# A change to a kernel

A Trainium2 kernel in raw Bass. Each change is traced through the code before it is run; then its result is given, and at the end why.

## The inputs

From the reference program:

~~~python
D_MODEL = 1024
BATCH = 1
SEQ = 1024
DEPTH = 2
GRID_W = 64
Q_BLOCK = 128
HEAD_DIM = 64
EPS = 1e-6
ROPE_THETA = 10000.0
A_HEADS = 8
A_KV_HEADS = 2
A_GROUPS = A_HEADS // A_KV_HEADS
A_Q = A_HEADS * HEAD_DIM
A_KV = A_KV_HEADS * HEAD_DIM
A_OUT = A_Q
B_HEADS = 8
B_NOPE = 64
B_ROPE = 32
B_V = 64
B_Q_LORA = 256
B_KV_LORA = 128
B_OUT = B_HEADS * B_V
C_HEADS = 16
C_KV_HEADS = 4
C_GROUPS = C_HEADS // C_KV_HEADS
C_Q = C_HEADS * HEAD_DIM
C_KV = C_KV_HEADS * HEAD_DIM
WINDOW = 128
EVEN_IN = A_Q + 2 * A_KV + A_OUT + B_Q_LORA + B_KV_LORA + B_ROPE + B_OUT
EVEN_MIX = A_OUT + B_OUT
ODD_IN = C_Q + 2 * C_KV + C_Q
ODD_MIX = C_Q
N_EVEN = (DEPTH + 1) // 2
N_ODD = DEPTH // 2
DEPTH_2 = 1
CHUNK = 64
D_MIX = D_MODEL
D_LRU = D_MIX // 2
LRU_BLOCKS = 8
LRU_BLOCK = D_LRU // LRU_BLOCKS
CONV_WIDTH = 4
LRU_C = 8.0
GLA_HEADS = 4
GLA_DV = (D_MIX - D_LRU) // GLA_HEADS
GLA_DK = GLA_DV // 2
GLA_K = GLA_HEADS * GLA_DK
GLA_V = GLA_HEADS * GLA_DV
GATE_RANK = 16
GATE_TAU = 16.0
def setup_inputs(seed=0):
    out = dict(first_inputs(seed))
    for name, value in second_inputs(seed + 1).items():
        if name != "x":
            out[name + "_2"] = value
    return out
def setup_inputs(seed=0):
    import zlib
    import numpy as np
    out = dict(_drawn_inputs(seed))
    spreads = {}
    factors = {'norm_w': 8.0,
     'a_q_norm': 8.0,
     'a_k_norm': 8.0,
     'b_q_lora_norm': 8.0,
     'b_kv_lora_norm': 8.0,
     'c_sink': 8.0,
     'norm1_2': 2.899,
     'lru_ba_2': 36.326,
     'lru_bi_2': 32.542,
     'gla_b_alpha_2': 8.0,
     'gla_norm_2': 6.818,
     'norm2_2': 4.29,
     'final_norm_2': 7.767,
     'conv_b_2': 3.217}
    for name, (base, spread) in spreads.items():
        noise = np.random.default_rng([zlib.crc32(name.encode()), seed]).standard_normal(out[name].shape)
        drawn = base * np.exp(spread * noise) if base else spread * noise
        out[name] = __import__('jax').numpy.asarray(drawn.astype(out[name].dtype))
    for name, factor in factors.items():
        out[name] = (out[name] * factor).astype(out[name].dtype)
    return out
~~~

## The kernel

This version passes the check below. Parts that the changes do not touch are left out, as marked.

~~~python
from contextlib import ExitStack
import numpy as np
import concourse.bass as bass
from concourse import mybir
F32 = mybir.dt.float32
F32R = mybir.dt.float32r
ALU = mybir.AluOpType
ACT = mybir.ActivationFunctionType
AX_X = mybir.AxisListType.X
P = 128
SEQ = 1024
DM = 1024
TT = SEQ // P
DT = DM // P
HALF = 512
HD = 64
EPS = 1e-6
GRID_W = 64
# ... lines 19 to 26 left out
D_FF = 2816
# ... lines 28 to 33 left out
def shape_constants():
# ... lines 35 to 43 left out
    row, col = tok // GRID_W, tok % GRID_W
# ... lines 45 to 47 left out
    at = angles(tok, B_ROPE)
# ... lines 49 to 56 left out
    at, where = 0, {}
# ... lines 58 to 61 left out
class Signal:
    def __init__(self, sem, known):
        self.sem, self.known, self.n, self.values = sem, known, 0, {}
    def up(self, *key, by=1):
        self.n += by
        self.values[key] = self.n
        return self.sem, by
    def landed(self, *key):
        return self.up(*key, by=16)
    def at(self, *key):
        return self.sem, (1 if self.known is None else self.known[key])
# ... lines 73 to 79 left out
    def up(self, *key):
        return self.chain.up(self.name, *key)
    def at(self, *key):
        return self.chain.at(self.name, *key)
def rows(i, n=P):
    return slice(i * n, (i + 1) * n)
def halves(h):
    return slice(h * HALF, (h + 1) * HALF)
def build(nc, d, where, known):
    pe, act, dve, pool, sp = nc.tensor, nc.scalar, nc.vector, nc.gpsimd, nc.sync
# ... lines 90 to 95 left out
    def place(name, kb, shape, dt=F32):
        return nc.alloc_sbuf_tensor_at(name, shape, dt, offset=BASE + int(kb * 1024))
# ... lines 98 to 100 left out
    ps = ctx.enter_context(nc.psum_tensor("ps", [P, 8, HALF], F32))
    def pair(b, r=slice(0, P)):
        return ps[r, b:b + 2, :].rearrange("p b n -> p (b n)")
# ... lines 104 to 124 left out
    SQX = place("SQX", 35, [P, 3, SEQ])
    MIX = place("MIX", 79.5, [P, DT, SEQ])
# ... lines 127 to 135 left out
    FIRST = Stage(X, SQX, HH, HL)
    LAST = Stage(place("XF", 143.5, [P, DT, SEQ]), place("SQF", 67.25, [P, 3, SEQ]), None, None)
# ... lines 138 to 156 left out
    w_high, w_low, w_used = signal("w_high"), signal("w_low"), signal("w_used")
    ev_act, ev_dve = signal("ev_act"), signal("ev_dve")
# ... lines 159 to 179 left out
    def pe_feature(t, k, high, low):
        s, w = t % 2, tiles[t]
        _, wh, wl = places(t)
        if k == 0:
            pe.wait_ge(*w_low.at(t))
            if t >= 2:
                pe.wait_ge(*evicted(t - 2))
        both = WH[:, s, 0:w.kt, 0:w.out]
        terms = ((both, high), (both, low)) if w.stacked else ((wh, high), (wh, low), (wl, high))
        for n, (wt, x) in enumerate(terms):
            for h in range(2):
                last = pe.matmul(ps[0:w.out, 2 * s + h, :], wt[:, k, :], x[:, k, halves(h)],
                                 start=(k == 0 and n == 0), stop=(k == w.kt - 1 and n == len(terms) - 1))
        if k == w.kt - 1:
            last.then_inc(*w_used.up(t))
        return last
    def pe_tile(t, high, low, made=None, beside=None):
        for k in range(tiles[t].kt):
            if made:
                pe.wait_ge(*made(k))
            pe_feature(t, k, high, low)
            if beside:
                beside(k)
# ... lines 203 to 253 left out
    S_OUT = [tile(cols(d["w_out_2"][0], i * P), gone="dve") for i in range(8)]
# ... lines 255 to 259 left out
    spread_made, spread_turned = signal("spread_made"), signal("spread_turned")
# ... lines 261 to 281 left out
    def pe_stay_awake(n, bank):
        for _ in range(n):
            pe.matmul(ps[:, bank, 0:P], IDENT[:, :], IDENT[:, :], start=True, stop=True)
    def pe_token_sums(n, bank, buffer=SQX, summed=sq_summed, by_halves=True):
        if not by_halves:
            pe.wait_ge(*summed.at(n, DT - 1))
        for t in range(TT):
            if by_halves and t % 4 == 0:
                pe.wait_ge(*summed.at(n, DT - 1, t // 4))
            last = pe.matmul(ps[:, bank, t:t + 1], buffer[:, 2, rows(t)], ONEC[:, 0:1], start=True, stop=True)
        last.then_inc(*tok_summed.up(n))
# ... lines 293 to 299 left out
    def dve_spread(n, rc, at=FIRST, spot=None):
# ... lines 301 to 305 left out
    def pe_spread(n, at=FIRST, spot=None, bank=6):
        spot = at.sq[:, 0, :] if spot is None else spot
        for t in range(TT):
            if t % 4 == 0:
                pe.wait_ge(*spread_made.at(n, t // 4))
            last = pe.transpose(pair(bank)[:, rows(t)], spot[:, rows(t)], IDENT[:, :])
        last.then_inc(*spread_turned.up(n))
# ... lines 313 to 337 left out
    m_high, m_low = signal("m_high"), signal("m_low")
# ... lines 339 to 345 left out
    def dve_last_residual(t, gate=None, at=FIRST):
# ... lines 347 to 351 left out
    def dve_residual(t, f, gate=None, at=FIRST):
# ... lines 353 to 382 left out
    col, packs = {}, []
# ... lines 384 to 393 left out
        col[name] = COLB[:, r0 + j:r0 + j + 1]
# ... lines 395 to 886 left out
    A.mix = lambda u: MIX[:, u // 2, halves(u % 2)]
# ... lines 888 to 892 left out
    A.value = lambda u, k, e: VA[:, k, rows(u // 4, HD)]
# ... lines 894 to 908 left out
    B.mix = lambda h: 4 + h // 2
# ... lines 910 to 912 left out
    B.values = lambda h: VB[:, :, rows(h, HD)]
# ... lines 914 to 1006 left out
    def dve_dense(D):
        g = D.tag
        for s in range(N + 6):
# ... lines 1010 to 1029 left out
            if s >= 7 and s % 2 == 1:
# ... lines 1031 to 1033 left out
                if not D.gate_by_pool:
                    mix = MIX[o, D.mix(h), rows(pg % 4, 2 * P)]
# ... lines 1036 to 1079 left out
    def pool_dense(D, beside=None):
        g = D.tag
        pool_values(D, 0)
        for s in range(N + 6):
# ... lines 1084 to 1091 left out
            if s >= 7 and s % 2 == 1:
# ... lines 1093 to 1095 left out
                mix = MIX[o, D.mix(h), rows(pg % 4, 2 * P)]
# ... lines 1097 to 1408 left out
    def sp_b_proj():
# ... lines 1410 to 1412 left out
        sp.dma_start(UV[:, :], d["b_w_uv"][0].rearrange("c h e -> c (h e)")).then_inc(*uv_in.landed())
# ... lines 1414 to 1499 left out
    def pool_attention_b():
        pool.wait_ge(*vb_copied.at(TT - 1))
        pool.wait_ge(*w_used.at(B_PROJ[-1]))
# ... lines 1503 to 1508 left out
    def sp_even_out():
# ... lines 1510 to 1513 left out
        sp.dma_start(X[:, :, :], d["spill"]).then_inc(*x_back.landed(0))
# ... lines 1515 to 1602 left out
    def sp_odd_pair(j):
        if j >= 2:
            sp.wait_ge(*od_wlow.at(od_end(j - 2)))
        elif j == 1:
            sp.wait_ge(*w_used.at(ODD_KV[3]))
# ... lines 1608 to 1611 left out
        for g in range(2):
            for dst, src in cols(odd_in, c0 + g * P)(O_W[j % 2][g][:, :, :]):
                sp.dma_start(dst, src).then_inc(*ow_in[j % 2].landed(j, g))
    def sp_gates_out(j):
        for g in range(2):
            sp.wait_ge(*gate_made.at(j, g))
            sp.dma_start(d["gates"][:, 2 * j + g, :], GST[:, g, :]).then_inc(*gates_out[g].landed(j))
    def sp_gates_in():
        for f in range(8):
# ... lines 1621 to 1628 left out
            sp.dma_start(mix_of(f), d["gates"][:, f, :]).then_inc(*gates_in[f // 2].landed(f))
    def sp_odd_proj():
        for t in ODD_KV[:3]:
            sp_weights(t)
        sp.wait_ge(*ev_dve.at(EVEN_OUT[-1]))
        sp.dma_start(d["spill"], X[:, :, :]).then_inc(*x_spilled.landed(1))
        sp_weights(ODD_KV[3])
        sp.dma_start(AWAY[:, :], const("away")).then_inc(*c_tables.landed(0))
        sp.dma_start(SLOPE[:, :], const("slopes")).then_inc(*c_tables.landed(1))
        sp.dma_start(SINK[:, :], d["c_sink"][0:1, :].to_broadcast([P, C_HEADS])).then_inc(*c_tables.landed(2))
# ... lines 1639 to 1676 left out
    def act_odd_high(o):
        for i in range(2):
            act.wait_ge(*od_sum.at(o, i))
            if o == THREE:
                act.wait_ge(*w_used.at(ODD_KV[0]))
            elif o in (SIX, FOUR):
                act.wait_ge(*w_used.at(ODD_KV[3]))
# ... lines 1684 to 1687 left out
    def act_odd_weight(q):
# ... lines 1689 to 1692 left out
        else:
# ... lines 1694 to 1696 left out
            else:
                act.wait_ge(*w_used.at(ODD_KV[2]))
# ... lines 1699 to 1713 left out
    def act_odd_gates(j):
        for g in range(2):
            for n in range(2):
                act.wait_ge(*od_whole(j, g, n))
            act.activation(GST[:, g, :], GST[:, g, :], ACT.Silu).then_inc(*gate_made.up(j, g))
    def act_odd_proj():
# ... lines 1720 to 1724 left out
        act.activation(SP8[:, 0, :], col["lambda"], ACT.Abs).then_inc(*soft.up("abs"))
# ... lines 1726 to 1752 left out
    def pool_odd_sum(q):
# ... lines 1754 to 1760 left out
        else:
            pool.wait_ge(*w_used.at(ODD_KV[2]))
            pool.wait_ge(*w_low.at(ODD_KV[3]))
        pool.tensor_tensor(O_WS[q % ORING][:, :, :], od_block(j, *a), od_block(j, *b), op).then_inc(*od_wsum.up(q))
    def pool_odd_low(q):
# ... lines 1766 to 1768 left out
        pool.tensor_tensor(O_WL[q % ORING][:, :, :], src, O_WH[q % ORING][:, :, :].bitcast(F32),
                           ALU.subtract).then_inc(*od_wlow.up(q))
# ... lines 1771 to 1783 left out
    def dve_odd_sum(o):
        for i in range(2):
            c, e = slice(2 * i, 2 * i + 2), slice(DT // 2 + 2 * i, DT // 2 + 2 * i + 2)
            r11, r12, r21, r22 = O_RAW[:, c, T_1], O_RAW[:, c, T_2], O_RAW[:, e, T_1], O_RAW[:, e, T_2]
            if o == THREE:
                dve.wait_ge(*od_raw.at(DT // 2 + 2 * i + 1))
                dve.wait_ge(*w_used.at(ODD_KV[0]))
# ... lines 1791 to 1804 left out
    def dve_odd_low(o):
        for i in range(2):
            c = slice(2 * i, 2 * i + 2)
            dve.wait_ge(*od_high.at(o, i))
            dve.tensor_tensor(O_X[o][1][:, c, :], O_RSUM[o][:, c, :], O_X[o][0][:, c, :].bitcast(F32),
                              ALU.subtract).then_inc(*od_low.up(o, i))
    def dve_odd_adds(q):
        j, o = O_STEPS[q]
        for g, n, sign in O_SHARES[o]:
            sharers = od_sharers(j, g, n)
            i = sharers.index(o)
            if i:
# ... lines 1817 to 1821 left out
                dve.tensor_tensor(od_out(j, g, n), od_out(j, g, n), ps[:, q % 8, :],
                                  ALU.add if sign > 0 else ALU.subtract).then_inc(*od_added.up(j, o, g, n))
    def dve_softplus():
# ... lines 1825 to 1846 left out
        for j, f in enumerate((-LRU_C, -2 * LRU_C, LRU_C)):
            dve.tensor_scalar(NSP[:, j, :], SP8[:, 7, :], f, None, ALU.mult).then_inc(*soft.up("scaled", j))
# ... lines 1849 to 1874 left out
    C_G = place("C_G", 78.5, [P, 2 * P])
# ... lines 1876 to 1947 left out
        last = len(O_STEPS)
# ... lines 1949 to 1953 left out
        for it in range(NG + 2):
# ... lines 1955 to 1986 left out
    def dve_c_out(g):
        i, n = g // TT, g % TT
        mix = mix_pair(i, n)
        spread, summed = (ps[:, 7, 2 * P * j:2 * P * (j + 1)].rearrange("p (t n) -> p t n", t=2) for j in (1, 0))
        gate = C_G[:, :].rearrange("p (t n) -> p t n", t=2)
# ... lines 1992 to 1994 left out
        dve.tensor_tensor(gate, spread, mix, ALU.mult).then_inc(*c_gated.up(g))
        dve.wait_ge(*c_gated.at(g))
        dve.tensor_tensor(mix, summed, gate, ALU.mult).then_inc(*c_mixed.up(g))
    def dve_attention_c():
        dve.wait_ge(*c_sinks.at())
        for it in range(NG + 2):
# ... lines 2001 to 2036 left out
        for it in range(NG + 1):
# ... lines 2038 to 2070 left out
        for it in range(NG + 1):
# ... lines 2072 to 2087 left out
    rc_squared, scale_copied, gains_made = signal("rc_squared"), signal("scale_copied"), signal("gains_made")
    def sp_odd_out():
# ... lines 2090 to 2093 left out
        sp.dma_start(X[:, :, :], d["spill"]).then_inc(*x_back.landed(1))
        for t in ODD_OUT[2:]:
            sp_weights(t)
    out_freed = signal("out_freed")
    raw_high, raw_low = signal("raw_high"), signal("raw_low")
    def act_raw_high(f):
        if f < DT - 1:
            act.wait_ge(*out_freed.at(f))
        else:
            act.wait_ge(*w_used.at(ODD_OUT[-1]))
        act.activation(HH[:, f, :], X[:, f, :], ACT.Copy, scale=GAINS[:, f:f + 1]).then_inc(*raw_high.up(f))
    def dve_raw_low(f):
        dve.wait_ge(*raw_high.at(f))
        dve.scalar_tensor_tensor(HL[:, f, :], X[:, f, :], GAINS[:, f:f + 1], HH[:, f, :].bitcast(F32), ALU.mult,
                                 ALU.subtract).then_inc(*raw_low.up(f))
# ... lines 2109 to 2115 left out
    def act_odd_out():
# ... lines 2117 to 2124 left out
        for f, t in enumerate(ODD_OUT[:-1]):
            act_high(t + 1)
            act.wait_ge(*ev_dve.at(t))
# ... lines 2128 to 2135 left out
        for h in range(2):
            act.wait_ge(*(ev_dve.at(t) if h else ev_dve.at(t, 0)))
# ... lines 2138 to 2147 left out
    def dve_odd_out():
# ... lines 2149 to 2152 left out
        dve.tensor_tensor(GAINS[:, :], col["final_norm"], col["norm1"], ALU.mult).then_inc(*gains_made.up())
# ... lines 2154 to 2169 left out
        dve.tensor_scalar(RC2[:, :], ps[:, 4, 0:TT], EPS / DM, EPS * EPS, ALU.mult, ALU.add).then_inc(*rc_squared.up())
        dve.wait_ge(*rc_squared.at())
        dve.scalar_tensor_tensor(MS[:, :], ps[:, 5, 0:TT], 1.0 / DM, RC2[:, :], ALU.mult, ALU.add).then_inc(*ms_made.up("gained"))
# ... lines 2173 to 2184 left out
    HM, LM = place("HM", 3, [P, DT, SEQ], F32R), place("LM", 35, [P, DT, SEQ], F32R)
# ... lines 2186 to 2206 left out
    def sp_second_proj():
        for j, t in enumerate(S_PROJ):
            sp_weights(t)
            if j == 2:
                sp.wait_ge(*bd_clear.at())
                for m, w in enumerate((d["lru_wa_2"], d["lru_wi_2"])):
                    for b in range(2):
                        sp.dma_start(BD[rows(b, HD), :, m, rows(b, HD)],
                                     w[0].rearrange("(t b) i n -> b i t n", b=2)[b]).then_inc(*bd_in.landed(m, b))
                for b in range(2):
                    sp.dma_start(WAL[rows(b, 16), :], d["gla_w_alpha_2"][0]).then_inc(*gla_in.landed(0, b))
            if j == 4:
                sp.wait_ge(*x_updated.at(DT - 1))
                sp.dma_start(INS[:, :], const("inside")).then_inc(*gla_in.landed(1))
                sp.dma_start(d["spill"], X[:, :, :]).then_inc(*x_spilled.landed(2))
    def pe_recurrent(t):
# ... lines 2223 to 2225 left out
        else:
            pe.wait_ge(*bd_in.at(1, 1))
            pe.wait_ge(*scale_copied.at())
# ... lines 2229 to 2336 left out
    def act_recurrent(t):
# ... lines 2338 to 2340 left out
        act.activation(RG[:, :], pair(4), ACT.Sigmoid, bias=col["lru_ba"][:, t:t + 1]).then_inc(*lru_r.up(t))
        if t:
            act.wait_ge(*lru_h.at(t - 1))
        act.activation(IG[:, :], pair(6), ACT.Sigmoid, bias=col["lru_bi"][:, t:t + 1]).then_inc(*lru_i.up(t))
# ... lines 2345 to 2352 left out
    def act_log_gates():
        for f in range(2):
            act.wait_ge(*gla_mm.at(f))
            act.activation(LA[f][:, :], pair(4 + 2 * f), ACT.Identity, bias=col["b_alpha"][:, f:f + 1]).then_inc(*gla_z.up(f))
# ... lines 2357 to 2380 left out
    def act_mix_high(f):
        act.wait_ge(*gate_mixed.at(f))
        act.activation(HM[:, f, :], MIX[:, f, :], ACT.Copy).then_inc(*m_high.up(2, f))
    def act_inverse():
        act.wait_ge(*w_low.at(S_PROJ[0]))
        act.wait_ge(*spread_turned.at("gained"))
        act.activation(INV[:, :], pair(6), ACT.Copy).then_inc(*inv_made.up())
    def act_scale():
        act.wait_ge(*spread_turned.at(2))
        act.activation(SCALE, pair(4), ACT.Copy).then_inc(*scale_copied.up())
    def act_second_proj():
        act_inverse()
        act_scale()
        for j, t in enumerate(S_PROJ):
# ... lines 2395 to 2423 left out
            if j >= 13:
                act.wait_ge(*evicted(t))
                act.activation(GATE[:, j % 2, :], GATE[:, j % 2, :],
                               ACT.Gelu_apprx_tanh if j < 17 else ACT.Silu).then_inc(*gate_raised.up(j - 13))
# ... lines 2428 to 2431 left out
    def dve_evict_scaled(j):
# ... lines 2433 to 2436 left out
        dve.wait_ge(*w_used.at(t))
# ... lines 2438 to 2451 left out
        dve.scalar_tensor_tensor(dst, pair(2 * (t % 2), r), scale, INV[r, :], ALU.mult, ALU.mult).then_inc(*ev_dve.up(t))
# ... lines 2453 to 2475 left out
    def dve_decay(f):
        dve.wait_ge(*gla_ln.at(f))
        dve.scalar_tensor_tensor(LA[f][:, :], LA[f][:, :], 0.0, T3[f][:, :], ALU.min, ALU.subtract).then_inc(*gla_lg.up(f))
# ... lines 2479 to 2484 left out
        dve.tensor_tensor(T3[f][:, :].rearrange("p (c t) -> p c t", t=CHUNK),
                          chunks[:, :, CHUNK - 1:CHUNK].to_broadcast([P, NCH, CHUNK]), chunks,
                          ALU.subtract).then_inc(*gla_left.up(f))
# ... lines 2488 to 2506 left out
    def dve_output_move(hd):
        dve.wait_ge(*o_sq.at(hd))
        dve.tensor_scalar(MIX[:, 4 + hd, :], pair(4 + 2 * (hd % 2)), col["gla_norm"], None, ALU.mult).then_inc(*o_moved.up(hd))
# ... lines 2510 to 2521 left out
    def dve_mix(f):
# ... lines 2523 to 2529 left out
        dve.tensor_tensor(LM[:, f, :], MIX[:, f, :], HM[:, f, :].bitcast(F32), ALU.subtract).then_inc(*m_low.up(2, f))
    def dve_second_clear():
        dve.memset(BD[:, :, :, :], 0.0).then_inc(*bd_clear.up())
    def dve_second_proj():
# ... lines 2534 to 2540 left out
        dve.wait_ge(*scale_copied.at())
        for f in range(DT):
            dve.scalar_tensor_tensor(X[:, f, :], X[:, f, :], col["final_norm"][:, f:f + 1], SCALE, ALU.mult,
# ... lines 2544 to 2575 left out
                dve_evict_scaled(j)
        dve_mix(7)
    def sp_second_out():
        sp_weights(S_OUT[0])
        sp_weights(S_OUT[1])
        sp.wait_ge(*w_used.at(S_PROJ[-1]))
        sp.dma_start(LAST.x[:, 0:2, :], d["spill"][:, 0:2, :]).then_inc(*x_first.landed())
        sp.dma_start(LAST.x[:, 2:DT, :], d["spill"][:, 2:DT, :]).then_inc(*x_back.landed(2))
        for t in S_OUT[2:]:
# ... lines 2585 to 2602 stand in the diff
            pool_low(t)
        pool_first_weights()
    def dve_second_out():
        dve_no_squares(3, LAST.sq)
        for f, t in enumerate(S_OUT):
            if f == 0:
                dve.wait_ge(*x_first.at())
            elif f == 2:
                dve.wait_ge(*x_back.at(2))
# ... lines 2612 to 2621 stand in the diff
    NPAIR, NPROD, RING, HK, NPLAIN = D_FF // P, 7, 6, DT // 2, 2
    M3, M5, M2, M6, M4, M1, M7 = range(NPROD)
    BANK = (0, 1, 2, 3, 0, 1, 2)
    WS = place("WS", 119.5, [P, DT, 2, P])
# ... lines 2626 to 2641 stand in the diff
    m_copied, m_added, silu_made, product_made = (signal("m_copied"), signal("m_added"), signal("silu_made"),
                                                  signal("product_made"))
    ow_loaded, ow_high, ow_low = signal("ow_loaded"), signal("ow_high"), signal("ow_low")
    a_high, a_low, y_done, y_added = signal("a_high"), signal("a_low"), signal("y_done"), signal("y_added")
# ... lines 2646 to 2651 stand in the diff
              M7: ((0, 1), (1, 1), ALU.subtract), M6: ((1, 0), (0, 0), ALU.subtract)}
    W_PLAIN = {M3: (0, 0), M4: (1, 1)}
    H_SUMS = {M3: ((0, 1), (1, 1), ALU.subtract), M4: ((1, 0), (0, 0), ALU.subtract), M1: ((0, 0), (1, 1), ALU.add),
              M6: ((0, 0), (0, 1), ALU.add), M7: ((1, 0), (1, 1), ALU.add)}
    CHUNKS = slice(0, 2), slice(2, 4)
    def at_use(j, o):
        return 4 * j + o if j < NPLAIN else 4 * NPLAIN + NPROD * (j - NPLAIN) + o
    def is_sum(j, o):
        return j >= NPLAIN and o in W_SUMS
    def plain_block(j, o):
        return W_PLAIN[o] if j >= NPLAIN else divmod(o, 2)
    def sp_pair(j):
        if j > NPLAIN:
            sp.wait_ge(*ws_sum.at(at_use(j - 1, M7)))
            sp.wait_ge(*ws_low.at(at_use(j - 1, M4)))
        elif j:
            sp.wait_ge(*ws_low.at(at_use(j - 1, 3)))
        else:
            sp.wait_ge(*w_low.at(S_OUT[-1]))
        w = d["w_ffn_in_2"][0].rearrange("(k p) n -> p k n", p=P)
        for g in range(2):
            sp.dma_start(WS[:, :, g, :], w[:, :, g * D_FF + j * P:g * D_FF + (j + 1) * P]).then_inc(*ws_loaded.landed(j, g))
    def sp_ffn():
# ... lines 2675 to 2685 stand in the diff
        pool.wait_ge(*ws_loaded.at(j, 1))
        if q >= RING:
            pool.wait_ge(*ws_used.at(q - RING))
        pool.tensor_tensor(WSR[:, q % RING, :, :], w_block(*a), w_block(*b), op).then_inc(*ws_sum.up(q))
    def act_weight_high(j, o):
        q = at_use(j, o)
        if is_sum(j, o):
            act.wait_ge(*ws_sum.at(q))
            src = WSR[:, q % RING, :, :]
        else:
            act.wait_ge(*ws_loaded.at(j, 1))
            if q >= RING:
                act.wait_ge(*ws_used.at(q - RING))
            src = w_block(*plain_block(j, o))
        act.activation(WSH[:, q % RING, :, :], src, ACT.Copy).then_inc(*ws_high.up(q))
    def pool_weight_low(j, o):
        q = at_use(j, o)
        src = WSR[:, q % RING, :, :] if is_sum(j, o) else w_block(*plain_block(j, o))
        pool.wait_ge(*ws_high.at(q))
# ... lines 2705 to 2720 stand in the diff
        if o == M7:
# ... lines 2722 to 2729 stand in the diff
        if o in (M4, M1):
            act.wait_ge(*ws_used.at(at_use(NPLAIN - 1, 3)))
        for i, c in enumerate(CHUNKS):
            act.wait_ge(*b_sum.at(o, i))
            act.activation(OPERAND[o][:, 0, c, :], BR[o][:, c, :], ACT.Copy).then_inc(*b_high.up(o, i))
    def dve_operand_low(o):
        for i, c in enumerate(CHUNKS):
            dve.wait_ge(*b_high.at(o, i))
            dve.tensor_tensor(OPERAND[o][:, 1, c, :], BR[o][:, c, :], OPERAND[o][:, 0, c, :].bitcast(F32),
                              ALU.subtract).then_inc(*b_low.up(o, i))
    def pe_plain(j, g, k):
        c, i = divmod(k, HK)
        q = at_use(j, 2 * g + c)
        if i == 0:
# ... lines 2744 to 2754 stand in the diff
    def pe_product(j, o):
        q = at_use(j, o)
        pe.wait_ge(*ws_low.at(q))
        if o == M4:
            pe.wait_ge(*m_copied.at(j, M3, 1))
        elif o == M1:
            pe.wait_ge(*m_copied.at(j, M5, 0))
            pe.wait_ge(*m_added.at(j, "3+5"))
        elif o == M7:
# ... lines 2764 to 2770 stand in the diff
            if j == NPLAIN and o in H_SUMS and k % 2 == 0:
                pe.wait_ge(*b_low.at(o, k // 2))
            for n, (w, x) in enumerate(((WSH, 0), (WSH, 1), (WSL, 0))):
                last = pe.matmul(ps[:, BANK[o], :], w[:, q % RING, k, :], OPERAND[o][:, x, k, :], start=(k == 0 and n == 0),
                                 stop=(k == HK - 1 and n == 2))
        last.then_inc(*ws_used.up(q))
    def last_half(j):
        return 1 if j < NPLAIN else 0
    def pe_ffn_out(j, n, first=True, last=True):
        ah, al, owh, owl = buffers(j)
        if n == 0:
            pe.wait_ge(*ow_low.at(j))
            pe.wait_ge(*a_high.at(j, last_half(j)))
        for m, (w, x) in enumerate(((owh, ah), (owl, ah), (owh, al))):
            if n == 0 and m == 2:
                pe.wait_ge(*a_low.at(j, last_half(j)))
            for h in range(2):
                done = pe.matmul(ps[:, 4 + 2 * (n % 2) + h, :], w[:, rows(n)], x[:, halves(h)], start=(first and m == 0),
                                 stop=(last and m == 2))
        return done
    def pe_y_free(r, n):
        if n >= 2:
            pe.wait_ge(*y_added.at(r, n - 2))
        elif r:
            pe.wait_ge(*y_added.at(r - 1, n + DT - 2))
    def pe_y(r, n):
# ... lines 2797 to 2814 stand in the diff
                if j <= LAST_Y and 1 <= o <= 4:
                    pe_y(j - 1, 2 * o - 2)
                    pe_y(j - 1, 2 * o - 1)
        r = LAST_Y
        for n in range(2):
            pe_y_free(r, n)
            pe_ffn_out(r, n, last=False)
        for n in range(DT):
            if n >= 2:
                pe_y_free(r, n)
                pe_ffn_out(r, n, last=False)
            pe_ffn_out(r + 1, n, first=False).then_inc(*y_done.up(r, n))
# ... lines 2827 to 2831 left out
    def act_a_high(j, h):
        act.wait_ge(*product_made.at(j, h))
        if 1 <= j < NPAIR - 1:
            act.wait_ge(*y_done.at(j - 1, DT - 1))
        act.activation(buffers(j)[0][:, halves(h)], CU[:, halves(h)], ACT.Copy).then_inc(*a_high.up(j, h))
    def act_copy_products(j, o):
        act.wait_ge(*ws_used.at(at_use(j, o)))
        for i, dst in enumerate({M3: (CG[:, N2], CU[:, N2]), M5: (CG[:, N1],), M2: (CU[:, N1],)}[o]):
            act.wait_ge(*(product_made if o == M5 or i == 0 and o == M3 else a_low).at(j - 1, last_half(j - 1)))
            act.activation(dst, ps[:, BANK[o], :], ACT.Copy).then_inc(*m_copied.up(j, o, i))
    def act_out_high(j):
        act.wait_ge(*ow_loaded.at(j))
        if j == NPAIR - 1:
# ... lines 2845 to 2869 stand in the diff
        for o in range(3):
            act_weight_high(NPLAIN, o)
        act_silu(1)
        act_weight_high(NPLAIN, 3)
        act_weight_high(NPLAIN, 4)
        act_out_high(1)
        act_a_high(1, 0)
        act_a_high(1, 1)
        act_weight_high(NPLAIN, 5)
        act_operand_high(M4)
        act_operand_high(M1)
        for j in range(NPLAIN, NPAIR):
            more = j + 1 < NPAIR
            act_weight_high(j, M7)
            act_copy_products(j, M3)
            act_copy_products(j, M5)
            if more:
                act_weight_high(j + 1, 0)
            act_copy_products(j, M2)
            act_silu_half(j, 1)
            for o in range(1, 4):
                if j == NPLAIN and o == 3:
                    act_operand_high(M7)
                if more:
                    act_weight_high(j + 1, o)
            act_out_high(j)
            if more:
                act_weight_high(j + 1, 4)
            act_a_high(j, 1)
            act_silu_half(j, 0)
            act_a_high(j, 0)
            if more:
# ... lines 2902 to 2908 stand in the diff
        pool_weight_low(j, o)
    def pool_first_weights():
        for o in range(4):
            pool_weight_low(0, o)
    def pool_ffn():
        pool_next(1, 0)
        pool_next(1, 1)
        pool_out_low(0)
        pool_next(1, 2)
# ... lines 2918 to 2922 left out
        for j in range(NPLAIN, NPAIR):
            more = j + 1 < NPAIR
            pool_next(j, M7)
# ... lines 2926 to 2932 left out
    def dve_add(j, name, after, dst, a, b, op=ALU.add, copied=None, waits=()):
        dve.wait_ge(*ws_used.at(at_use(j, after)))
        if copied:
            dve.wait_ge(*m_copied.at(j, *copied))
        for key in waits:
            dve.wait_ge(*m_added.at(j, key))
        dve.tensor_tensor(dst, a, b, op).then_inc(*m_added.up(j, name))
    def dve_after(j, o):
# ... lines 2941 to 2946 stand in the diff
            dve_add(j, "3-2+6", M6, CU[:, N2], CU[:, N2], bank[BANK[M6]], waits=("3-2",))
        elif o == M4:
            dve_add(j, "4-5", M4, CG[:, N1], bank[BANK[M4]], CG[:, N1], ALU.subtract)
            dve_add(j, "2+4", M4, CU[:, N1], CU[:, N1], bank[BANK[M4]])
# ... lines 2951 to 2971 stand in the diff
                          ALU.subtract).then_inc(*a_low.up(j, h))
    def dve_y(r, n):
# ... lines 2974 to 2985 stand in the diff
        for j in range(NPLAIN):
            if j:
                dve_operand_sum(M1)
                for n in range(DT):
                    dve_y(j - 1, n)
                    if n == 1:
# ... lines 2992 to 2997 stand in the diff
            dve_a_low(j, 1)
        dve_operand_low(M4)
        for j in range(NPLAIN, NPAIR):
            for o in range(1, NPROD):
                dve_after(j, o)
                if j <= LAST_Y and o <= 4:
                    dve_y(j - 1, 2 * o - 2)
                    dve_y(j - 1, 2 * o - 1)
                if j == NPLAIN:
                    if o == M5:
                        dve_operand_low(M1)
                    elif o == M2:
                        dve_operand_sum(M7)
                    elif o == M6:
                        dve_operand_low(M7)
        for n in range(DT):
            dve_y(LAST_Y, n)
            if n == 0:
                dve_no_squares(4, LAST.sq)
            else:
                dve_add_square(4, n - 1, LAST.sq)
    OUT = place("OUT", 3, [P, TT, DM])
# ... lines 3020 to 3026 left out
    def sp_end():
        out_rows = d["out"][0].rearrange("(t p) n -> t p n", p=P)
        for t in range(TT):
            sp.wait_ge(*out_scaled(t))
            sp.dma_start(out_rows[t], OUT[:, t, :]).then_inc(*stored.landed(t))
# ... lines 3032 to 3035 left out
    def pe_end():
        pe.wait_ge(*y_added.at(LAST_Y, DT - 2))
        pe_stay_awake(10, 5)
        for t in range(2):
            pe_end_turn(t, DT - 1).then_inc(*out_turned.up(t))
        pe_token_sums(4, 4, LAST.sq, by_halves=False)
# ... lines 3042 to 3051 left out
    def act_end():
        for f in range(DT):
            act.wait_ge(*y_added.at(LAST_Y, f))
            act_square(4, f, at=LAST)
            act.activation(XG[:, f, :], LAST.x[:, f, :], ACT.Copy, scale=col["final2"][:, f:f + 1]).then_inc(*x_gained.up(f))
# ... lines 3057 to 3163 left out
~~~

## The check

Each version is built for the chip and then run in the instruction-level simulator with its race detector on. The run must end, and the outputs must be finite and agree with the reference within bounds. A version can fail by a data race, a semaphore race, a deadlock, NaN or inf, wrong values, a read of memory that it has not written, or a refusal by the build. The simulator fills memory that was never written with NaN and refuses most reads of bytes that still belong to an earlier tile. The race detector takes semaphore waits and drains, with what follows from them, as order. Queue order serves between TensorE's matmuls and transposes, except in the row-tile case below; on another engine it does not order a compute instruction's write after an earlier compute instruction's read, whatever the distance. It also counts as data races, when nothing orders them, two engines on one PSUM bank and 32-partition quadrant, reads included; two matmuls from different row tiles of one tiling mode into one bank and quadrant; and two Pool instructions in which different Q7 cores both read or both write the same 16 partitions, the cores being counted from each operand's start partition. A wait on an engine's compute instruction covers its earlier compute instructions. Most reads of SBUF or PSUM bytes last written under another tensor's name are refused, padding included.

## Change 1, to the kernel above

~~~diff
--- before.py
+++ after.py
@@ -2585,18 +2585,21 @@
             sp_weights(t)
     def pe_second_out():
         for f, t in enumerate(S_OUT):
-            pe_tile(t, HM, LM, made=(lambda k: m_low.at(2, k)) if f == 0 else None)
-        pe_stay_awake(8, 4)
-        pe_token_sums(3, 4, LAST.sq)
-        pe_stay_awake(5, 5)
-        pe_spread(3, LAST)
-        pe_stay_awake(13, 0)
+            if f < DT - 1:
+                pe_tile(t, HM, LM, made=(lambda k: m_low.at(2, k)) if f == 0 else None)
+        for k in range(DT):
+            last = pe_feature(t, k, HM, LM)
+            if k % 2 and k < DT - 1:
+                last.then_inc(*out_freed.up("mix", k))
     def act_second_out():
         def more(f, h=None):
             if f == 6:
                 for o in range(4):
                     act_weight_high(0, o)
+                for k in BLOCKS[:-1]:
+                    act_block_high(k)
         act_out_tiles(S_OUT, 3, more, at=LAST)
+        act_block_high(BLOCKS[-1])
         act_root(3)
     def pool_second_out():
         for t in S_OUT:
@@ -2612,10 +2615,18 @@
             if f == DT - 1:
                 break
             dve_residual(t, f, at=LAST)
+            dve_block(f)
             dve_add_square(3, f, LAST.sq)
+        for k in BLOCKS[:4]:
+            dve_block_low(k)
         dve_last_residual(t, at=LAST)
+        dve_block(DT - 1)
+        for k in BLOCKS[4:6]:
+            dve_block_low(k)
         for h in range(2):
             dve_add_last_square(3, h, LAST.sq)
+        for k in BLOCKS[6:]:
+            dve_block_low(k)
         dve.wait_ge(*tok_summed.at(3))
         dve_inverse_root(3, ps[:, 4, 0:TT], RC)
         dve_spread(3, RC, LAST)
@@ -2626,16 +2637,19 @@
     WSH, WSL = place("WSH", 83, [P, RING, HK, P], F32R), place("WSL", 95, [P, RING, HK, P], F32R)
     WSR = place("WSR", 95, [P, RING, HK, P])
     B_AT = dict(zip((M2, M4, M1, M5, M3, M7, M6), (3, 19, 35, 51, 67, 175.5, 191.5)))
-    HC = [place(f"HC{c}", 3 + 32 * c, [P, 2, 2, HK, HALF], F32R) for c in range(2)]
+    HC = [place(f"HC{c}", 3 + 32 * c, [P, HK, 2, 2, HALF], F32R) for c in range(2)]
+    BLOCKS = (0, 4, 1, 5, 2, 6, 3, 7)
     HS = {o: place(f"HS{o}", B_AT[o], [P, 2, HK, HALF], F32R) for o in (M3, M7, M6)}
-    OPERAND = {M2: HC[0][:, 0], M4: HC[0][:, 1], M1: HC[1][:, 0], M5: HC[1][:, 1], M3: HS[M3][:, :], M7: HS[M7][:, :],
+    QUARTER = [[HC[c][:, :, n].rearrange("p k x t -> p x k t") for n in range(2)] for c in range(2)]
+    OPERAND = {M2: QUARTER[0][0], M4: QUARTER[0][1], M1: QUARTER[1][0], M5: QUARTER[1][1], M3: HS[M3][:, :], M7: HS[M7][:, :],
                M6: HS[M6][:, :]}
     RAW = [place("RAW0", B_AT[M6], [P, 2, HK, HALF]), place("RAW1", B_AT[M7], [P, 2, HK, HALF])]
     BR = {M3: place("BR", B_AT[M3] + 8, [P, HK, HALF]), M4: RAW[1][:, 0], M1: RAW[1][:, 1], M6: RAW[0][:, 1], M7: RAW[1][:, 1]}
     CG, CU = place("CG", 107, [P, SEQ]), place("CU", 111, [P, SEQ])
-    OW = place("OW", 131.5, [P, DM])
+    OW = [place("OW0", 131.5, [P, DM]), place("OW1", 63, [P, DM])]
     A_OW = [[place(f"{n}{i}", kb, [P, SEQ], F32R) for n, kb in zip(("AH", "AL", "OWH", "OWL"), kbs)]
-            for i, kbs in enumerate(((115, 127.5, 135.5, 139.5), (51, 55, 59, 63)))]
+            for i, kbs in enumerate(((115, 127.5, 135.5, 131.5), (39, 47, 55, 63)))]
+    TOKENS = place("TOKENS", 139.5, [P, SEQ])
     ws_loaded, ws_sum, ws_high, ws_low, ws_used = (signal("ws_loaded"), signal("ws_sum"), signal("ws_high"), signal("ws_low"),
                                                    signal("ws_used"))
     b_raw, b_sum, b_high, b_low = signal("b_raw"), signal("b_sum"), signal("b_high"), signal("b_low")
@@ -2646,6 +2660,8 @@
     LAST_Y, N1, N2 = NPAIR - 2, halves(0), halves(1)
     def buffers(j):
         return A_OW[1 if j == NPAIR - 1 else 0]
+    def out_weight(j):
+        return OW[1 if j == NPAIR - 1 else 0][:, :]
     def w_block(g, k):
         return WS[:, HK * k:HK * (k + 1), g, :]
     W_SUMS = {M5: ((0, 0), (0, 1), ALU.add), M2: ((1, 0), (1, 1), ALU.add), M1: ((0, 0), (1, 1), ALU.add),
@@ -2675,11 +2691,15 @@
         sp_pair(0)
         for j in range(NPAIR):
             if j:
-                sp_pair(j)
+                if j + 1 < NPAIR:
+                    sp_pair(j + 1)
+                sp.wait_ge(*(y_done.at(j - 1, DT - 1) if j < NPAIR - 1 else ws_used.at(at_use(j, M5))))
                 sp.wait_ge(*ow_low.at(j - 1))
             else:
                 sp.wait_ge(*w_used.at(S_OUT[-1]))
-            sp.dma_start(OW[:, :], d["w_ffn_out_2"][0][rows(j), :]).then_inc(*ow_loaded.landed(j))
+            sp.dma_start(out_weight(j), d["w_ffn_out_2"][0][rows(j), :]).then_inc(*ow_loaded.landed(j))
+            if j == 0:
+                sp_pair(1)
     def pool_weight_sum(j, o):
         q = at_use(j, o)
         a, b, op = W_SUMS[o]
@@ -2705,16 +2725,18 @@
         pool.tensor_tensor(WSL[:, q % RING, :, :], src, WSH[:, q % RING, :, :].bitcast(F32), ALU.subtract).then_inc(*ws_low.up(q))
     def dve_block(f):
         c, i = divmod(f, HK)
-        dve.scalar_tensor_tensor(RAW[c][:, :, i, :], LAST.x[:, f, :].rearrange("p (n t) -> p n t", n=2), col["norm2"][:, f:f + 1],
-                                 ps[:, 6:8, :], ALU.mult, ALU.mult).then_inc(*b_raw.up(f))
+        dve.wait_ge(*ev_dve.at(S_OUT[f]))
+        dve.tensor_scalar(RAW[c][:, :, i, :], LAST.x[:, f, :].rearrange("p (n t) -> p n t", n=2), col["norm2"][:, f:f + 1],
+                          None, ALU.mult).then_inc(*b_raw.up(f))
     def act_block_high(f):
         c, i = divmod(f, HK)
         act.wait_ge(*b_raw.at(f))
-        act.activation(HC[c][:, :, 0, i, :], RAW[c][:, :, i, :], ACT.Copy).then_inc(*b_high.up("block", f))
+        act.wait_ge(*(out_freed.at("mix", 2 * i + 1) if i < HK - 1 else w_used.at(S_OUT[-1])))
+        act.activation(HC[c][:, i, :, 0, :], RAW[c][:, :, i, :], ACT.Copy).then_inc(*b_high.up("block", f))
     def dve_block_low(f):
         c, i = divmod(f, HK)
         dve.wait_ge(*b_high.at("block", f))
-        dve.tensor_tensor(HC[c][:, :, 1, i, :], RAW[c][:, :, i, :], HC[c][:, :, 0, i, :].bitcast(F32),
+        dve.tensor_tensor(HC[c][:, i, :, 1, :], RAW[c][:, :, i, :], HC[c][:, i, :, 0, :].bitcast(F32),
                           ALU.subtract).then_inc(*b_low.up("block", f))
     def dve_operand_sum(o):
         a, b, op = H_SUMS[o]
@@ -2722,8 +2744,7 @@
             dve.wait_ge(*b_low.at(M1, 1))
         else:
             dve.wait_ge(*b_low.at("block", DT - 1))
-            if o != M3:
-                dve.wait_ge(*b_sum.at(M3, 1))
+            dve.wait_ge(*(spread_turned.at(3) if o == M3 else b_sum.at(M3, 1)))
         for i, c in enumerate(CHUNKS):
             dve.tensor_tensor(BR[o][:, c, :], RAW[a[0]][:, a[1], c, :], RAW[b[0]][:, b[1], c, :], op).then_inc(*b_sum.up(o, i))
     def act_operand_high(o):
@@ -2744,11 +2765,11 @@
             pe.wait_ge(*ws_low.at(q))
         if j == 0:
             pe.wait_ge(*b_low.at("block", k))
-        elif k == 0:
-            pe.wait_ge(*(product_made.at(j - 1, 1) if g else silu_made.at(j - 1)))
+        if k == 0:
+            pe.wait_ge(*(m_added.at(j - 1, "value" if g else "gate") if j else ev_dve.at(S_OUT[DT - 2:][(S_OUT[0] + g) % 2])))
         for m, (w, x) in enumerate(((WSH, 0), (WSH, 1), (WSL, 0))):
             for n in range(2):
-                last = pe.matmul(ps[:, 2 * g + n, :], w[:, q % RING, i, :], HC[c][:, n, x, i, :], start=(k == 0 and m == 0),
+                last = pe.matmul(ps[:, 2 * g + n, :], w[:, q % RING, i, :], HC[c][:, i, n, x, :], start=(k == 0 and m == 0),
                                  stop=(k == DT - 1 and m == 2))
         if i == HK - 1:
             last.then_inc(*ws_used.up(q))
@@ -2764,7 +2785,7 @@
             pe.wait_ge(*m_copied.at(j, M2, 0))
             pe.wait_ge(*m_added.at(j, "3-2"))
         elif j == NPLAIN:
-            pe.wait_ge(*(silu_made.at(j - 1) if o in (M3, M5) else product_made.at(j - 1, 1)))
+            pe.wait_ge(*m_added.at(j - 1, "gate" if o in (M3, M5) else "value"))
         else:
             pe.wait_ge(*m_added.at(j - 1, {M3: "2+4", M5: "value", M2: "gate", M6: "3-2+6"}[o]))
         for k in range(HK):
@@ -2797,18 +2818,20 @@
         pe_y_free(r, n)
         pe_ffn_out(r, n).then_inc(*y_done.up(r, n))
     def pe_ffn():
-        for k in range(DT - 2):
-            for g in range(2):
-                pe_plain(0, g, k)
-        for g in range(2):
-            for k in range(DT - 2, DT):
-                pe_plain(0, g, k)
+        for i in range(0, DT, 2):
+            for g in (range(2) if i else (S_OUT[0] % 2, (S_OUT[0] + 1) % 2)):
+                for k in BLOCKS[i:i + 2]:
+                    pe_plain(0, g, k)
+            if i == 2:
+                pe_token_sums(3, 4, LAST.sq)
+            elif i == 4:
+                pe_spread(3, LAST)
         for j in range(1, NPLAIN):
-            for o in range(4):
+            for o, ys in enumerate((range(2), range(2, 5), range(5, DT), ())):
                 for k in range(HK * (o % 2), HK * (o % 2 + 1)):
                     pe_plain(j, o // 2, k)
-                pe_y(j - 1, 2 * o)
-                pe_y(j - 1, 2 * o + 1)
+                for n in ys:
+                    pe_y(j - 1, n)
         for j in range(NPLAIN, NPAIR):
             for o in range(NPROD):
                 pe_product(j, o)
@@ -2845,25 +2868,25 @@
             act.wait_ge(*ws_used.at(at_use(j, M5)))
         elif j:
             act.wait_ge(*y_done.at(j - 1, DT - 1))
-        act.activation(buffers(j)[2][:, :], OW[:, :], ACT.Copy).then_inc(*ow_high.up(j))
+        act.activation(buffers(j)[2][:, :], out_weight(j), ACT.Copy).then_inc(*ow_high.up(j))
+    def act_inverse_by_token():
+        act.wait_ge(*spread_turned.at(3))
+        act.activation(TOKENS[:, :], pair(6), ACT.Copy).then_inc(*scale_copied.up("tokens"))
     def act_silu(j):
-        act.wait_ge(*ws_used.at(at_use(j, 1)))
-        if j:
-            act.wait_ge(*product_made.at(j - 1, 1))
-        act.activation(CG[:, :], pair(0), ACT.Silu).then_inc(*silu_made.up(j))
+        act.wait_ge(*m_added.at(j, "gate"))
+        act.activation(CG[:, :], CG[:, :], ACT.Silu).then_inc(*silu_made.up(j))
     def act_silu_half(j, h):
-        act.wait_ge(*m_added.at(j, "3+5" if h else "gate"))
+        act.wait_ge(*m_added.at(j, "scaled gate", h))
         act.activation(CG[:, halves(h)], CG[:, halves(h)], ACT.Silu).then_inc(*silu_made.up(j, h))
     def act_ffn():
-        for f in range(DT):
-            act_block_high(f)
-            if f in (3, 4):
-                act_weight_high(1, f - 3)
+        act_weight_high(1, 0)
+        act_weight_high(1, 1)
+        act_inverse_by_token()
         act_out_high(0)
+        act_operand_high(M3)
         act_silu(0)
         act_weight_high(1, 2)
         act_weight_high(1, 3)
-        act_operand_high(M3)
         act_a_high(0, 0)
         act_a_high(0, 1)
         act_operand_high(M6)
@@ -2902,7 +2925,7 @@
                 act_weight_high(j + 1, 5)
     def pool_out_low(j):
         pool.wait_ge(*ow_high.at(j))
-        pool.tensor_tensor(buffers(j)[3][:, :], OW[:, :], buffers(j)[2][:, :].bitcast(F32), ALU.subtract).then_inc(*ow_low.up(j))
+        pool.tensor_tensor(buffers(j)[3][:, :], out_weight(j), buffers(j)[2][:, :].bitcast(F32), ALU.subtract).then_inc(*ow_low.up(j))
     def pool_next(j, o):
         if is_sum(j, o):
             pool_weight_sum(j, o)
@@ -2941,6 +2964,7 @@
         bank = [ps[:, b, :] for b in range(4)]
         if o == M5:
             dve_add(j, "3+5", M5, CG[:, N2], CG[:, N2], bank[BANK[M5]], copied=(M5, 0))
+            dve_by_token(j, CG, "gate", 1, "3+5")
         elif o == M2:
             dve_add(j, "3-2", M2, CU[:, N2], CU[:, N2], bank[BANK[M2]], ALU.subtract, copied=(M2, 0))
         elif o == M6:
@@ -2951,21 +2975,34 @@
         elif o == M1:
             dve_add(j, "1+4-5", M1, CG[:, N1], CG[:, N1], bank[BANK[M1]], waits=("4-5",))
             dve_add(j, "value", M1, CU[:, N2], CU[:, N2], bank[BANK[M1]], waits=("3-2+6",))
+            dve_by_token(j, CU, "value", 0, "2+4")
+            dve_by_token(j, CU, "value", 1, "value")
             dve_product(j, 1)
         elif o == M7:
             dve_add(j, "gate", M7, CG[:, N1], CG[:, N1], bank[BANK[M7]], waits=("1+4-5",))
+            dve_by_token(j, CG, "gate", 0, "gate")
             dve_a_low(j, 1)
             dve_product(j, 0)
             dve_a_low(j, 0)
+    def dve_by_token(j, values, name, h, made):
+        dve.wait_ge(*m_added.at(j, made))
+        dve.tensor_tensor(values[:, halves(h)], values[:, halves(h)], TOKENS[:, halves(h)], ALU.mult).then_inc(
+            *m_added.up(j, "scaled " + name, h))
+    def dve_plain(j, g, name, values):
+        if g == 0 and j == 0:
+            dve.wait_ge(*scale_copied.at("tokens"))
+        elif g == 0:
+            dve.wait_ge(*product_made.at(j - 1, 1))
+        dve.wait_ge(*ws_used.at(at_use(j, 2 * g + 1)))
+        dve.tensor_tensor(values[:, :], pair(2 * g), TOKENS[:, :], ALU.mult).then_inc(*m_added.up(j, name))
     def dve_product(j, h):
         if j < NPLAIN:
             dve.wait_ge(*silu_made.at(j))
-            dve.wait_ge(*ws_used.at(at_use(j, 3)))
-            dve.tensor_tensor(CU[:, halves(h)], ps[:, 2 + h, :], CG[:, halves(h)], ALU.mult).then_inc(*product_made.up(j, h))
+            dve.wait_ge(*m_added.at(j, "value"))
         else:
             dve.wait_ge(*silu_made.at(j, h))
-            dve.wait_ge(*m_added.at(j, ("2+4", "value")[h]))
-            dve.tensor_tensor(CU[:, halves(h)], CU[:, halves(h)], CG[:, halves(h)], ALU.mult).then_inc(*product_made.up(j, h))
+            dve.wait_ge(*m_added.at(j, "scaled value", h))
+        dve.tensor_tensor(CU[:, halves(h)], CU[:, halves(h)], CG[:, halves(h)], ALU.mult).then_inc(*product_made.up(j, h))
     def dve_a_low(j, h):
         dve.wait_ge(*a_high.at(j, h))
         dve.tensor_tensor(buffers(j)[1][:, halves(h)], CU[:, halves(h)], buffers(j)[0][:, halves(h)].bitcast(F32),
@@ -2974,12 +3011,6 @@
         dve.wait_ge(*y_done.at(r, n))
         dve.tensor_tensor(LAST.x[:, n, :], pair(4 + 2 * (n % 2)), LAST.x[:, n, :], ALU.add).then_inc(*y_added.up(r, n))
     def dve_ffn():
-        dve.wait_ge(*spread_turned.at(3))
-        for f in range(DT + 1):
-            if f < DT:
-                dve_block(f)
-            if f:
-                dve_block_low(f - 1)
         dve_operand_sum(M3)
         dve_operand_sum(M4)
         dve_operand_low(M3)
@@ -2992,6 +3023,8 @@
                         dve_operand_sum(M6)
                     elif n == 3:
                         dve_operand_low(M6)
+            dve_plain(j, 0, "gate", CG)
+            dve_plain(j, 1, "value", CU)
             dve_product(j, 0)
             dve_product(j, 1)
             dve_a_low(j, 0)
~~~

### Trace

1. The hunks, in order.
 - PE second-out: the last tile runs feature by feature, with `out_freed("mix", k)`; the root's matmuls move away.
 - ACT/DVE second-out: block splitting moves in.
 - Layout: HC becomes k-major; QUARTER, OW0/OW1, a moved A_OW, and TOKENS at 139.5 KiB.
 - `out_weight`. SP order of `sp_pair` and OW loads.
 - `dve_block` drops the rms factor; `act_block_high` gains a wait; M3's sum waits for `spread_turned`.
 - `pe_plain`, `pe_product` and `pe_ffn` waits and order.
 - ACT copies TOKENS; silu reads CG; DVE adds `dve_by_token` and `dve_plain`.

2. Does HC overwrite HM/LM too early? HM is at 3 KiB and LM at 35, 4 KiB per feature. HC0 is at 3 and HC1 at 35, with `[P, HK, 2, 2, HALF]`, 8 KiB per i. HC[c][:, i] therefore covers features 2i and 2i+1 of HM (c=0) or LM (c=1). i=0 waits `out_freed("mix",1)`, i=1 waits 3, i=2 waits 5, and i=3 waits `w_used.at(S_OUT[-1])`. After the loop `t` is S_OUT[7]. `pe_feature` returns its last matmul; k=1,3,5 attach the new increment and k=7 its own `w_used`, so no matmul carries both. Matmuls complete in program order, so earlier tiles' reads are covered. The low halves follow `b_high`. Closed.

3. RAW is now written while S_OUT still runs. RAW1 is 175.5–191.5 and RAW0 191.5–207.5. XF ends at 175.5, SQF at 79.25, MIX at 111.5. `dve_block(0)` waits `ev_dve.at(S_OUT[0])`, which needs tile 0 and so `m_low(2,7)`: the mixing stage is over by then. The placement of the older tensors there is left out. No printed S_OUT buffer overlaps.

4. Can ACT and DVE deadlock in second-out? ACT at f=6 issues weight highs 0..3, then blocks 0,4,1,5,2,6,3. Block 6 needs `b_raw(6)`, issued by DVE before `dve_add_square(3,6)`. Block 3 needs the last tile of PE, which needs only evictions up to S_OUT[5] and already prepared weights. None of these needs DVE's later work, so either position of ACT's square relative to `more(6)` works. DVE then does lows 0,4,1,5, the last residual, `dve_block(7)`, lows 2,6, last squares, lows 3,7. ACT issues block 7 after its squares and before `act_root(3)`; DVE asks for low 7 before the inverse root. No cycle.

5. PE's order against that. i=0 needs lows 0,4; i=2 needs 1,5; token sums need the last squares, which follow lows 2,6; then i=4, spread, i=6 with 3,7. DVE makes lows 3,7 before the root. Nothing on DVE before the spread waits for i=6. Closed.

6. Banks of `pe_plain(0)`. Tile t uses banks 2(t%2) and the next. The index `(S_OUT[0]+g)%2` gives S_OUT[6] when g equals S_OUT[0]'s parity, else S_OUT[7]: the last tile in that pair. Features go 0,4,1,5,2,6,3,7, so `start` at 0 is first and `stop` at 7 last. Weights are awaited at k=0 and k=4 (i=0), and `ws_used` rises at 3 and 7. Token sums use bank 4 and the spread 6–7, apart from banks 0–3.

7. Do the y products hit bank 6 before ACT has copied TOKENS? `pe_ffn_out(0,0)` waits `a_high(0,1)`; ACT issues `act_inverse_by_token` earlier, and a wait on an engine's compute instruction covers its earlier compute instructions. Bank 4's reader on DVE precedes the spread and hence that too.

8. M3's buffers: BR is 75–83 and HS[M3] 67–83, over SQF 67.25–79.25. `spread_turned.at(3)` is waited before BR's first write, and it follows the token sums' reads of SQF[:,2] and the spread's reads of SQF[:,0]. HS[M3]'s high follows `b_sum`. Closed.

9. Operands: `HC[c][:, :, n]` is p,k,x,t; rearranged, `[:, x, k, :]` picks the same tile that `HC[c][:, i, :, x, :]` wrote. M1 quarters are 35,43,51,59 (+4); M5's are 39,47,55,63 (+4). A_OW[1] has AH 39, AL 47, OWH 55, OWL/OW1 63: exactly M5's. SP waits `ws_used.at(at_use(21, M5))` before loading OW1; ACT's OWH has the same wait; AH follows a product that comes after M5. PE's M1 and M7 operands are untouched.

10. OWL0 lies on OW0 (131.5). `pool_out_low` reads OW0 and writes OWL0 at equal addresses elementwise, after ACT's read (`ow_high`). The next DMA into OW0 waits `y_done(j-1,7)` and `ow_low(j-1)`, so PE's reads are done; ACT reads OW0 only after that DMA. The last pair uses OW1, so OWL0 of pair 20 survives until its y products. TOKENS at 139.5–143.5 is written after `spread_turned(3)`, past every S_OUT matmul. Closed.

11. SP queue. j=1: `sp_pair(2)` needs `ws_low(1,3)`, use 7, which needs `ws_used(1)`; then `y_done(0,7)`, which needs pair 1's weights, loaded after OW(0). j=2: `sp_pair(3)` needs `ws_sum(2,M7)`, use 14, needing `ws_used(8)`, and `ws_low(2,M4)`; neither needs OW(2). Then `y_done(1,7)` comes from product o=4. `act_out_high(2)` waited for that y anyway. Pool's order here is partly left out, but `pool_next(j, M7)` opens its iteration. j=21 has no further pair. No cycle found.

12. `dve_plain`. j=0: TOKENS awaited, `ws_used` of uses 1 and 3. pair(0) is the one PSUM input, TOKENS in SBUF: legal. j=1: CG waits `product_made(0,1)`. Is CU's overwrite ordered after `dve_a_low(0,1)`, a read on the same engine? `dve_plain(1,1)` waits `ws_used` of use 7; PE had waited `a_low(0,1)` in `pe_ffn_out(0,0)` before that use. ACT's read is covered by `a_high(0,1)` likewise. All y of pair 0 finish after o=2, before DVE needs `ws_used` of pair 1, and PE's o=0 and o=2 need only pair 0's "gate" and "value". Closed.

13. Strassen pairs at j=2: M3 and M5 (banks 0,1) wait "gate" of pair 1, M2 and M6 (banks 2,3) "value": right. In later pairs, "3+5" completes the second gate half, "2+4" the first value half, "value" the second, "gate" the first. Each is scaled once after its own wait, and silu or product waits the scaled key. CG and CU are recopied only after `product_made` or `a_low`.

14. Numbers: block operands lack the inverse rms, and products mix token halves; the combinations separate halves before multiplying by that half's TOKENS. Linearity makes this exact up to rounding. Silu gets the scaled gate.

15. No fault was met. The riskiest access is HC over HM/LM during the last tile, closed by `act.wait_ge(*(out_freed.at("mix", 2 * i + 1) if i < HK - 1 else w_used.at(S_OUT[-1])))`. What remains open is the hidden tenancy of 175.5–207.5 and Pool's hidden order. The forecast is a pass.

Verdict before the run: it passes the check (chance of passing: 84 in 100).

### Result

The version passed the check. It also gave the right result on a Trainium2 chip.

## Why change 1 passed

A near version failed with a semaphore race:

~~~text
SemaphoreRace: SP (I-817) increments semaphore 244:ow_loaded from 336 to 352 and is not ordered after Activation (I-17136)'s wait for it >= 336, which can be met by SP (I-815) (incremented it to 336) and also by this update: on hardware the wait may pass after either.
~~~

From that version to this one:

~~~diff
--- before.py
+++ after.py
@@ -2695,4 +2695,5 @@
                     sp_pair(j + 1)
                 sp.wait_ge(*(y_done.at(j - 1, DT - 1) if j < NPAIR - 1 else ws_used.at(at_use(j, M5))))
+                sp.wait_ge(*ow_low.at(j - 1))
             else:
                 sp.wait_ge(*w_used.at(S_OUT[-1]))
@@ -2819,5 +2820,5 @@
     def pe_ffn():
         for i in range(0, DT, 2):
-            for g in (range(2) if i else ((S_OUT[0] + 1) % 2, S_OUT[0] % 2)):
+            for g in (range(2) if i else (S_OUT[0] % 2, (S_OUT[0] + 1) % 2)):
                 for k in BLOCKS[i:i + 2]:
                     pe_plain(0, g, k)
~~~

The easiest place to break was the semaphore `ow_loaded`, shared by all 22 loads of the output weight. Each adds 16, so pair 20 brings it to 336 and pair 21 to 352. In `act_out_high(20)` ACT waits for 336, and the next increment must be ordered after that wait or after the increments that it counts.

For j from 1 to 20, SP waits `y_done.at(j - 1, DT - 1)`. PE's product for it waited `ow_low.at(j)` for that pair, and Pool's low part waited `ow_high`, so ACT had passed its wait. Pair 21 instead waits `ws_used.at(at_use(j, M5))`. ACT issues `act_weight_high(21, 0)` and `act_weight_high(21, 1)` before `act_out_high(20)`, and M5 waits on "value", made before `dve_a_low(20, 1)` asks for `a_high`. M5 can therefore finish while ACT still waits for 336.

The line `sp.wait_ge(*ow_low.at(j - 1))` closes this through Pool and `ow_high`. The near version lacked it, and its message names the increment from 336 to 352 against ACT's wait for 336. Separate OW buffers protect the data, not the count. The rule behind the message is that an increment that can also satisfy an earlier wait must be ordered after it or after the increments that the wait counted. The Trainium skill's DMA page gives a kindred warning about two DMAs in flight on one semaphore.

The trace in hindsight. The forecast was right. Steps 10 and 11 came nearest: step 10 used `ow_low(j-1)` for the reuse of OW0, and step 11 walked the SP queue for cycles. Neither asked whether the load of pair 21 could raise `ow_loaded` while ACT still waited for pair 20, which is what the near version failed on. Step 15 named HC over HM and LM as riskiest; the run met nothing there. Step 4 leaned on the left-out `act_out_tiles`, step 11 on Pool's partly left-out order, and step 3 left the older tenants of 175.5 to 207.5 open; the pass settles these for the checker, and the right result on the chip is consistent with it.

To carry over. When a change gives the last DMA of a series its own buffer and a different gate, check that the gate still orders the DMA's semaphore increment after the consumer's wait on the previous count, or after the increments which that wait counts, even if the bytes no longer overlap.
